# A change to a kernel

A Trainium2 kernel in raw Bass. Each change is traced through the code before it is run; then its result is given, and at the end why.

## The inputs

From the reference program:

~~~python
D_MODEL = 1024
BATCH = 1
SEQ = 256
DEPTH = 1
HEAD_DIM = 64
N_HEADS_SB = 8
N_HEADS_MOBA = 8
D_SB = N_HEADS_SB * HEAD_DIM
D_MOBA = N_HEADS_MOBA * HEAD_DIM
SB_Q_BLOCK = 128
MOBA_BLOCK = 256
MOBA_TOPK = 3
MOBA_Q_CHUNK = 16
REL_BUCKETS = 32
REL_MAX_DIST = 128
N_EXPERTS = 32
TOP_K = 4
D_EXPERT = D_MODEL
SWIGLU_LIMIT = 7.0
SWIGLU_ALPHA = 1.702
RMS_EPS = 1e-6
IN_SPLIT_POINTS = (D_SB, 2 * D_SB, 3 * D_SB, 3 * D_SB + D_MOBA, 3 * D_SB + 2 * D_MOBA, 3 * D_SB + 3 * D_MOBA, 3 * D_SB + 3 * D_MOBA + D_MODEL)
D_IN_PROJ = 3 * D_SB + 3 * D_MOBA + 2 * D_MODEL
kernel_name = "hybrid_stickbreak_moba_moe_block"
_gather_blocks = jax.vmap(jax.vmap(lambda blk, idx: blk[idx]))
_drawn_inputs = setup_inputs
def setup_inputs(seed: int = 0) -> dict:
    key = jax.random.key(seed)
    ks = jax.random.split(key, 15)
    f32 = jnp.float32
    nrm = lambda k, shape, s: jax.random.normal(k, shape, f32) * s
    return {
        "x": nrm(ks[0], (BATCH, SEQ, D_MODEL), 1.0),
        "norm_mix_g": 1.0 + nrm(ks[1], (DEPTH, D_MODEL), 0.02),
        "w_in": nrm(ks[2], (DEPTH, D_MODEL, D_IN_PROJ), D_MODEL ** -0.5),
        "w_proj_sb": nrm(ks[3], (DEPTH, D_SB, D_MODEL), D_SB ** -0.5),
        "w_proj_moba": nrm(ks[4], (DEPTH, D_MOBA, D_MODEL), D_MOBA ** -0.5),
        "w_out": nrm(ks[5], (DEPTH, D_MODEL, D_MODEL), D_MODEL ** -0.5),
        "rel_bias": nrm(ks[6], (REL_BUCKETS, N_HEADS_MOBA), 0.5),
        "norm_ffn_g": 1.0 + nrm(ks[7], (DEPTH, D_MODEL), 0.02),
        "w_router": nrm(ks[8], (DEPTH, D_MODEL, N_EXPERTS), D_MODEL ** -0.5),
        "b_router": nrm(ks[9], (DEPTH, N_EXPERTS), 0.01),
        "w_gate_up": nrm(ks[10], (DEPTH, N_EXPERTS, D_MODEL, 2 * D_EXPERT), D_MODEL ** -0.5),
        "b_gate_up": nrm(ks[11], (DEPTH, N_EXPERTS, 2 * D_EXPERT), 0.02),
        "w_down": nrm(ks[12], (DEPTH, N_EXPERTS, D_EXPERT, D_MODEL), D_EXPERT ** -0.5),
        "b_down": nrm(ks[13], (DEPTH, N_EXPERTS, D_MODEL), 0.02),
        "norm_final_g": 1.0 + nrm(ks[14], (D_MODEL,), 0.02),
    }
def setup_inputs(seed=0):
    import zlib
    import numpy as np
    out = dict(_drawn_inputs(seed))
    spreads = {}
    factors = {'b_gate_up': 5.383, 'b_down': 6.134, 'norm_final_g': 2.876}
    for name, (base, spread) in spreads.items():
        noise = np.random.default_rng([zlib.crc32(name.encode()), seed]).standard_normal(out[name].shape)
        drawn = base * np.exp(spread * noise) if base else spread * noise
        out[name] = __import__('jax').numpy.asarray(drawn.astype(out[name].dtype))
    for name, factor in factors.items():
        out[name] = (out[name] * factor).astype(out[name].dtype)
    return out
~~~

## The kernel

This version passes the check below. Parts that the changes do not touch are left out, as marked.

~~~python
from contextlib import ExitStack
import numpy as np
import concourse.bass as bass
from concourse import mybir
ALU = mybir.AluOpType
ACT = mybir.ActivationFunctionType
F32 = mybir.dt.float32
BF16 = mybir.dt.bfloat16
I32 = mybir.dt.int32
U32 = mybir.dt.uint32
AX_X = mybir.AxisListType.X
P = 128
HEAD_DIM = 64
REL_MAX_DIST = 128
TOP_K = 4
SWIGLU_LIMIT = 7.0
SWIGLU_ALPHA = 1.702
RMS_EPS = 1e-6
MASKED = -1.0e30
SLOTS = 64
def bucket_rows(buckets, width):
    dist = np.arange(width) - (P - 1)
    n = np.maximum(dist, 0)
    exact = buckets // 2
    ratio = np.log(np.maximum(n, 1).astype(np.float64) / exact) / np.log(REL_MAX_DIST / exact)
    large = np.minimum(exact + (ratio * (buckets - exact) + 1e-9).astype(np.int64), buckets - 1)
    bucket = np.where(n < exact, n, large)
    rows = (np.arange(buckets)[:, None] == bucket[None, :]) & (dist >= 0)[None, :]
    return rows.astype(np.float32)
def hybrid_layer(nc, x, norm_mix_g, w_in, w_proj_sb, w_proj_moba, w_out, rel_bias, norm_ffn_g,
                 w_router, b_router, w_gate_up, b_gate_up, w_down, b_down, norm_final_g,
                 bucket_onehot, out):
    D = x.shape[2]
    T = x.shape[1]
    NT = T // P
    KD = D // P
    HSB = w_proj_sb.shape[1] // HEAD_DIM
    HMB = w_proj_moba.shape[1] // HEAD_DIM
    NH = HSB + HMB
    HALF = D // 2
    E = w_router.shape[2]
    BUCKETS = rel_bias.shape[0]
    UW = bucket_onehot.shape[1]
    SCALE = HEAD_DIM ** -0.5
    GU = 4
    DN = 2
    DN0 = 2 * GU
    RING = DN0 + DN
    SLOT = 4 * D
    AHEAD = 7
    TURN = 6
    MIXED = 3
    CH = 512
    NCH = w_in.shape[2] // CH
    TRI = 3 * P
    assert NT == 2 and KD == 8 and HSB == 8 and HMB == 8 and NCH == 10 and E == 32 and CH == HALF
    Q_SB, K_SB, V_SB, Q_MB, K_MB, V_MB = range(6)
# ... lines 58 to 69 left out
    NU = len(units)
    PLACE = dict(enumerate((0, 1, 2, 3, 6, 8, 9, 0, 1, 2)))
    LAST_UNIT = {c: max(n for n, u in enumerate(units) if u[1] == c) for c in range(NCH)}
    ctx = ExitStack()
    with ctx:
        def sb(name, shape, dt=F32):
            return ctx.enter_context(nc.sbuf_tensor(name, shape, dt))
        def sem(name):
            return ctx.enter_context(nc.semaphore(name))
        bank = [ctx.enter_context(nc.psum_tensor(f"bank{i}", [P, 512], F32)) for i in range(8)]
        z_bank = [bank[2], bank[3], bank[4], bank[7]]
        o_bank = [bank[5], bank[6]]
        PAIRS = NH // 2
        SB_PAIRS = HSB // 2
        ring = sb("ring", [P, RING, SLOT])
        resid = sb("resid", [P, NT, D])
        values = ring[:, 4, 0:NT * D].rearrange("p (t d) -> p t d", t=NT)
        bias = ring[:, 4, NT * D:SLOT].rearrange("p (h n) -> p h n", h=HMB)
        yT = ring[:, 5, 0:NH // 2 * T].rearrange("p (k n) -> p k n", n=T)
        att_s, att_w = (ring[:, 5, NH // 2 * T + 2 * TRI * i:NH // 2 * T + 2 * TRI * (i + 1)]
                        .rearrange("p (b n) -> p b n", b=2) for i in range(2))
        att_a, att_e = (ring[:, 7, KD * T + 2 * TRI * i:KD * T + 2 * TRI * (i + 1)]
                        .rearrange("p (b n) -> p b n", b=2) for i in range(2))
        colsT = ring[:, 7, 0:KD * T].rearrange("p (k n) -> p k n", k=KD)
        qkT = sb("qkT", [P, 16, T])
        gates = sb("gates", [P, NT, 2 * D])
# ... lines 96 to 100 left out
        onehot = sb("onehot", [P, NT, SLOTS], BF16)
        scatter_w = sb("scatter_w", [P, NT, P])
        router_w = sb("router_w", [P, KD, E])
        ident = sb("ident", [P, P])
        neg_tri = sb("neg_tri", [P, P])
        neg_one = extra[:, 0:P]
        before = sb("before", [P, P], BF16)
        ones_bf = sb("ones_bf", [P, P], BF16)
        expert_row = sb("expert_row", [3 * E, E + 1], BF16)
        expert_sel = sb("expert_sel", [3 * E, SLOTS], BF16)
        grow = sb("grow", [2 * KD, P])
        gcol = sb("gcol", [P, 2 * KD])
        stat = sb("stat", [P, 64])
        rel_sb = sb("rel_sb", [BUCKETS, HMB])
        b_rout = sb("b_rout", [P, E])
        mx = sb("mx", [P, 2, 2])
        nmx = sb("nmx", [P, 2, 2])
        rs = sb("rs", [P, 2, 2])
        rr = sb("rr", [P, 2, 2])
        rout = sb("rout", [P, NT, E])
        selb = sb("selb", [P, NT, E], BF16)
        gate_w = sb("gate_w", [P, NT, E])
        pick = sb("pick", [P, NT, E])
        rank = sb("rank", [P, NT, E])
        share = sb("share", [P, NT, E])
        top = sb("top", [P, NT, 8])
        cnt_i = sb("cnt_i", [P, 1], I32)
        cnt_f = sb("cnt_f", [P, 1])
        rrow = sb("rrow", [P, T])
        gslot = sb("gslot", [P, KD // 4, 4])
        pieces = [qkT[:, 4 * i:4 * i + 4, :].bitcast(BF16).rearrange("p a b -> p (a b)")
                  .rearrange("p (t d) -> p t d", t=NT) for i in range(3)]
        gatesT = gates[:, :, :].rearrange("p t d -> p (t d)").rearrange("p (g n) -> p g n", n=T)
        gate_t = gates[:, 0, 0:CH]
        sig_t = gates[:, 0, CH:2 * CH]
        up_t = gates[:, 0, 2 * CH:3 * CH]
        h_t = gates[:, 0, 3 * CH:4 * CH]
        y_t = gates[:, 1, 0:CH]
        y_last = gates[:, 1, 3 * CH:4 * CH]
        xeT = gates[:, 1, CH:2 * CH].rearrange("p (k s) -> p k s", k=KD)
        down_one = [resid[:, :, :].rearrange("p t d -> p (t d)"), extra[:, :]]
        xeT_one = y_last.rearrange("p (k s) -> p k s", k=KD)
        hT = gates[:, 1, 2 * CH:3 * CH].rearrange("p (c s) -> p c s", c=4)
        gateT = rrow[0:E, :]
        hot_sb = att_w[0:BUCKETS, 0, :]
        u_sb = att_e[0:HMB, 0, :]
        bdown_sb = qkT[0:E, 12:16, :].rearrange("p a b -> p (a b)")
        hT_last = gate_t.rearrange("p (c s) -> p c s", c=4)
        res2 = [qkT[:, 12:16, :].rearrange("p a b -> p (a b)"), gates[:, 0, 0:D]]
        trash = [t.rearrange("p t n -> p (t n)").bitcast(BF16) for t in
                 (onehot_w[:, :, :], onehot_g[:, :, :], scatter_w[:, :, :])] + [rrow[:, :].bitcast(BF16)]
        gfin = ring[:, 2, 0:D]
        hT_raw = gates[:, 1, :].rearrange("p (k n) -> p k n", k=KD)
        rawT = qkT[:, 8:16, :]
        diag = [att_s[:, t, 0:P] for t in range(NT)]
        u_dram = nc.dram_tensor("u_scratch", (HMB, UW), F32, kind="Internal").ap()
        def chunk_w(c):
            u = PLACE[c]
            return ring[:, u, :].rearrange("p (k n) -> p k n", k=KD)
        def flat(u0, u1):
            return ring[:, u0:u1, :].rearrange("p a b -> p (a b)")
        wp_sb = flat(3, 4).rearrange("p (k n) -> p k n", k=4)
        wp_mb = flat(6, 7).rearrange("p (k n) -> p k n", k=4)
        wo_sb = flat(8, 10).rearrange("p (k n) -> p k n", k=KD)
        x_in = sem("x_in")
        x_in2 = sem("x_in2")
        small_in = sem("small_in")
        u_in = sem("u_in")
        late_in = sem("late_in")
        first_in = [sem(f"first_in{q}") for q in range(4)]
        chunk_in = [sem(f"chunk_in{c}") for c in range(NCH)]
        proj_in = sem("proj_in")
        wout_in = sem("wout_in")
        slot_in = [sem(f"slot_in{s}") for s in range(RING)]
        half_in = sem("half_in")
        half_used = sem("half_used")
        spare_in = sem("spare_in")
        extra_in = sem("extra_in")
        gfin_in = sem("gfin_in")
        last_in = [sem(f"last_in{q}") for q in range(4)]
        consts = sem("consts")
        consts2 = sem("consts2")
        gcol_ps = sem("gcol_ps")
        gcol_rd = sem("gcol_rd")
        u_ps = sem("u_ps")
        u_rd = sem("u_rd")
        u_out = sem("u_out")
        bias_in = sem("bias_in")
        ssq = sem("ssq")
        rms_var = sem("rms_var")
        rms_std = sem("rms_std")
        raw_rd = sem("raw_rd")
        diag_rd = sem("diag_rd")
        rrow_ps = sem("rrow_ps")
        rrow_rd = sem("rrow_rd")
        normed = sem("normed")
        trans_ps = sem("trans_ps")
        cols_rd = sem("cols_rd")
        cols_act = sem("cols_act")
        unit_ps = sem("unit_ps")
        unit_rd = sem("unit_rd")
        z_ps = sem("z_ps")
        ln_rd = sem("ln_rd")
        softplus = sem("softplus")
        keep_rd = sem("keep_rd")
        mid_ps = sem("mid_ps")
        weight_raw = sem("weight_raw")
        weights_rd = sem("weights_rd")
        probT_rd = sem("probT_rd")
        score_rd = sem("score_rd")
        prob_raw = sem("prob_raw")
        prob_rd = sem("prob_rd")
        pv_ps = sem("pv_ps")
        pv_rd = sem("pv_rd")
        sigm_rd = sem("sigm_rd")
        out_ps = sem("out_ps")
        merged = sem("merged")
        hres_rd = sem("hres_rd")
        logit_ps = sem("logit_ps")
        pexp = sem("pexp")
        routed = sem("routed")
        weighted = sem("weighted")
        rank_ps = sem("rank_ps")
        gateT_ps = sem("gateT_ps")
        gateT_rd = sem("gateT_rd")
        count_rd = sem("count_rd")
        piece_rd = sem("piece_rd")
        bgu_rd = sem("bgu_rd")
        gain_rd = sem("gain_rd")
        turn_ps = sem("turn_ps")
        turn_d = sem("turn_d")
        turn_a = sem("turn_a")
        rstd_rd = sem("rstd_rd")
        left_p = sem("left_p")
        left_d = sem("left_d")
        third_rd = sem("third_rd")
        onehot_rd = sem("onehot_rd")
        weighted_rd = sem("weighted_rd")
        sel_rd = sem("sel_rd")
        gathered = sem("gathered")
        xe_rd = sem("xe_rd")
        gu_used = sem("gu_used")
        dn_used = sem("dn_used")
        gate_rd = sem("gate_rd")
        open_ps = sem("open_ps")
        up_raw = sem("up_raw")
        sig_rd = sem("sig_rd")
        h_rd = sem("h_rd")
        hT_ps = sem("hT_ps")
        hT_rd = sem("hT_rd")
        gT_ps = sem("gT_ps")
        gT_rd = sem("gT_rd")
        y_rd = sem("y_rd")
        scattered = sem("scattered")
        dve_step = sem("dve_step")
        act_step = sem("act_step")
        pool_step = sem("pool_step")
        pass_step = sem("pass_step")
        spread_rd = sem("spread_rd")
# ... lines 260 to 264 left out
        out_done = sem("out_done")
        block = ctx.enter_context(nc.Block())
        def most_tokens(eng):
            eng.wait_ge(count_rd, 1)
            return eng.value_load(cnt_i[0:1, 0:1], min_val=0, max_val=T)
        def more_passes(eng, body, largest):
            with eng.If(largest > SLOTS):
                with eng.Fori(1, T // SLOTS) as r:
                    with eng.If(largest > r * SLOTS):
                        body(r)
        @block.sync
        def _(sp):
            xt = x[0].rearrange("(t p) d -> p t d", p=P)
            def load_chunk(c):
                sp.dma_start(chunk_w(c), w_in[0].rearrange("(k p) n -> p k n", p=P)[:, :, c * CH:(c + 1) * CH]
                             ).then_inc(chunk_in[c], 16)
            sp.dma_start(resid[:, 0, :], xt[:, 0, :]).then_inc(x_in, 16)
            sp.dma_start(resid[:, 1, :], xt[:, 1, :]).then_inc(x_in2, 16)
            rows0 = w_in[0].rearrange("(k p) n -> p k n", p=P)
            for q in range(4):
                sp.dma_start(chunk_w(0)[:, 2 * q:2 * q + 2, :], rows0[:, 2 * q:2 * q + 2, 0:CH]).then_inc(first_in[q], 16)
            for c in range(1, AHEAD):
                load_chunk(c)
            sp.wait_ge(u_rd, 1)
            sp.dma_start(u_dram, u_sb[:, :]).then_inc(u_out, 16)
            sp.wait_ge(u_out, 16)
            sp.dma_start(bias[:, :, :], bass.AP(tensor=u_dram.tensor, offset=0, ap=[[1, P], [UW, HMB], [1, T]])
                         ).then_inc(bias_in, 16)
            for c in range(AHEAD, NCH):
                sp.wait_ge(unit_ps, LAST_UNIT[c - AHEAD] + 1)
                load_chunk(c)
            for c, w, src in ((3, wp_sb, w_proj_sb), (4, wp_mb, w_proj_moba)):
                sp.wait_ge(unit_ps, LAST_UNIT[c] + 1)
                sp.dma_start(w, src[0].rearrange("(k p) n -> p k n", p=P)).then_inc(proj_in, 16)
            sp.wait_ge(unit_ps, max(LAST_UNIT[5], LAST_UNIT[6]) + 1)
            sp.dma_start(wo_sb, w_out[0].rearrange("(k p) n -> p k n", p=P)).then_inc(wout_in, 16)
            gu = w_gate_up[0].rearrange("e (h p r) n -> e h p (r n)", p=P, r=4)
            dn = w_down[0].rearrange("e (s p r) n -> e s p (r n)", p=P, r=4)
            def rows_of(src, e, q):
                return src[e, q] if isinstance(e, int) else src[bass.ds(e, 1), q].rearrange("o p n -> p (o n)")
            def load_gu(e, base, s):
                part = slice(s % 2 * SLOT, (s % 2 + 1) * SLOT)
                sp.dma_start(ring[:, base + s, :], rows_of(gu, e, s // 2)[:, part]).then_inc(slot_in[base + s], 16)
            def load_gu_pair(e, base, h):
                sp.dma_start(flat(base + 2 * h, base + 2 * h + 2), rows_of(gu, e, h)).then_inc(slot_in[base + 2 * h], 16)
            def load_dn(e, q):
                sp.dma_start(ring[:, DN0 + q, :], rows_of(dn, e, q)).then_inc(slot_in[DN0 + q], 16)
            sp.wait_ge(unit_ps, LAST_UNIT[7] + 1)
            load_gu(0, 0, 0)
            sp.wait_ge(unit_ps, LAST_UNIT[8] + 1)
            load_gu(0, 0, 1)
            sp.wait_ge(unit_ps, NU)
            load_gu(0, 0, 2)
            sp.wait_ge(pv_ps, PAIRS)
            load_gu(1, GU, 0)
            load_gu(1, GU, 3)
            sp.wait_ge(out_ps, KD)
            load_gu(0, 0, 3)
            sp.wait_ge(out_ps, 2 * KD)
            load_gu(1, GU, 1)
            load_gu(1, GU, 2)
            sp.dma_start(extra[:, :], dn[1, 0][:, 2 * D:4 * D]).then_inc(extra_in, 16)
            sp.wait_ge(out_ps, 2 * KD + 4)
            for q in range(DN):
                load_dn(0, q)
            def load_gate_up(e, base, done, ss=range(GU)):
                for s in ss:
                    sp.wait_ge(gu_used, (e + done) * GU + (s + 1 - 2 * GU))
                    load_gu(e, base, s)
            def load_gate_up_wide(e, base, done, hs=range(2)):
                for h in hs:
                    sp.wait_ge(gu_used, (e + done) * GU + (2 * h + 2 - 2 * GU))
                    load_gu_pair(e, base, h)
            def load_down(e, done, qs=range(DN)):
                for q in qs:
                    sp.wait_ge(dn_used, (e + done) * DN + (q + 1 - DN))
                    load_dn(e, q)
            def last_down(done):
                sp.wait_ge(gu_used, (E - 2 + done) * GU + DN)
                sp.dma_start(ring[:, 0, :], dn[E - 1, 0]).then_inc(last_in[0], 16)
                sp.dma_start(ring[:, 1, 0:2 * D], dn[E - 1, 1][:, 0:2 * D]).then_inc(last_in[1], 16)
                sp.wait_ge(gu_used, (E - 2 + done) * GU + DN + 1)
                for j in (2, 3):
                    sp.dma_start(ring[:, 1, j * D:(j + 1) * D], dn[E - 1, 1][:, j * D:(j + 1) * D]).then_inc(last_in[j], 16)
            def experts(done):
                if isinstance(done, int):
                    sp.wait_ge(start_rd, 2 * NT)
                    sp.dma_start(down_one[0], dn[1, 0][:, 0:2 * D]).then_inc(spare_in, 16)
                    sp.wait_ge(half_used, 1)
                    sp.dma_start(ring[:, 0, 0:2 * D], rows_of(gu, 2, 0)[:, 0:2 * D]).then_inc(half_in, 16)
                    sp.wait_ge(gu_used, 1)
                    sp.dma_start(ring[:, 0, 2 * D:4 * D], rows_of(gu, 2, 0)[:, 2 * D:4 * D]).then_inc(slot_in[0], 16)
                    load_gate_up(2, 0, done, range(1, GU))
                    load_gate_up(3, GU, done)
                    load_down(1, done, range(1, DN))
                    sp.wait_ge(dn_used, 1)
                    load_dn(2, 0)
                else:
                    load_gate_up(2, 0, done)
                    load_gate_up(3, GU, done)
                    load_down(1, done)
                load_gate_up(4, 0, done)
                load_down(2, done, range(1, DN) if isinstance(done, int) else range(DN))
                load_gate_up(5, GU, done)
                load_down(3, done)
                load_gate_up(6, 0, done)
                load_down(4, done)
                with sp.Fori(2, TURN) as i:
                    load_gate_up_wide(i * 2 + 3, GU, done)
                    load_down(i * 2 + 1, done)
                    load_gate_up_wide(i * 2 + 4, 0, done)
                    load_down(i * 2 + 2, done)
                with sp.Fori(TURN, TURN + MIXED) as i:
                    load_gate_up_wide(i * 2 + 3, GU, done, range(0, 1))
                    load_down(i * 2 + 1, done)
                    load_gate_up_wide(i * 2 + 3, GU, done, range(1, 2))
                    load_gate_up_wide(i * 2 + 4, 0, done, range(0, 1))
                    load_down(i * 2 + 2, done)
                    load_gate_up_wide(i * 2 + 4, 0, done, range(1, 2))
                with sp.Fori(TURN + MIXED, E // 2 - 3) as i:
                    load_down(i * 2 + 1, done)
                    load_gate_up_wide(i * 2 + 3, GU, done)
                    load_down(i * 2 + 2, done)
                    load_gate_up_wide(i * 2 + 4, 0, done)
                load_down(E - 5, done)
                load_gate_up(E - 3, GU, done)
                load_down(E - 4, done)
                load_gate_up(E - 2, 0, done)
                load_down(E - 3, done)
                load_gate_up(E - 1, GU, done, range(0, 2))
                load_down(E - 2, done, range(0, 1))
                load_gate_up(E - 1, GU, done, range(2, GU))
                load_down(E - 2, done, range(1, DN))
                last_down(done)
            def another_pass(r):
                sp.wait_ge(dn_used, r * (E * DN))
                load_gate_up(0, 0, r * E)
                load_gate_up(1, GU, r * E)
                load_down(0, r * E)
                experts(r * E)
            experts(0)
            more_passes(sp, another_pass, most_tokens(sp))
            sp.dma_start(gfin, norm_final_g.rearrange("(o d) -> o d", o=1).to_broadcast([P, D])).then_inc(gfin_in, 16)
            for n in (1, 0, 2):
                sp.wait_ge(out_rd[n], 1)
                half = slice(n % 2 * CH, (n % 2 + 1) * CH)
                sp.dma_start(out[0].rearrange("(t p) d -> p t d", p=P)[:, n // 2, half], resid[:, n // 2, half]
                             ).then_inc(out_done, 16)
            sp.wait_ge(out_done, 16 * 2 * NT)
        @block.gpsimd
        def _(pool):
            steps = [0]
            def link(ins):
                steps[0] += 1
                ins.then_inc(pool_step, 1)
                pool.wait_ge(pool_step, steps[0])
            link(nc.gpsimd.memset(ident[:, :], 0.0))
            nc.gpsimd.affine_select(out=ident[:, :], in_=ident[:, :], compare_op=ALU.not_equal, fill=1.0, base=0,
                                    pattern=[[-1, P]], channel_multiplier=1).then_inc(consts, 1)
            nc.gpsimd.memset(neg_one[:, :], -1.0).then_inc(consts, 1)
            link(nc.gpsimd.memset(neg_tri[:, :], -1.0))
            nc.gpsimd.affine_select(out=neg_tri[:, :], in_=neg_tri[:, :], compare_op=ALU.is_ge, fill=0.0, base=0,
                                    pattern=[[-1, P]], channel_multiplier=1).then_inc(consts, 1)
            nc.gpsimd.memset(ones_bf[:, :], 1.0).then_inc(consts2, 1)
            link(nc.gpsimd.memset(before[:, :], 1.0))
            nc.gpsimd.affine_select(out=before[:, :], in_=before[:, :], compare_op=ALU.is_gt, fill=0.0, base=0,
                                    pattern=[[1, P]], channel_multiplier=-1).then_inc(consts2, 1)
            nc.gpsimd.iota(slot_no[:, :, :], pattern=[[0, 2 * NT], [1, SLOTS]], base=1, channel_multiplier=0,
                           allow_small_or_imprecise_dtypes=True).then_inc(consts2, 1)
            link(nc.gpsimd.memset(expert_row[:, :], 0.0))
            for a in range(3):
                ins = nc.gpsimd.affine_select(out=expert_row[:, :], in_=expert_row[:, :], compare_op=ALU.not_equal,
                                              fill=1.0, base=-a * E, pattern=[[-1, E + 1]], channel_multiplier=1)
                if a < 2:
                    link(ins)
            link(ins)
            def diagonal(t):
                return t.rearrange("p (b c) -> p b c", b=3)[:, 0:3:2, :]
            def mask(t, ready):
                nc.gpsimd.affine_select(out=diagonal(t), in_=diagonal(t), compare_op=ALU.is_gt, fill=0.0, base=0,
                                        pattern=[[0, 2], [1, P]], channel_multiplier=-1).then_inc(ready, 1)
            for p in range(SB_PAIRS + 1):
                for b in range(2):
                    if p >= 1:
                        pool.wait_ge(weight_raw, 2 * (p - 1) + b + 1)
                        mask(att_w[:, b, :], weights_rd)
                for b in range(2):
                    if p < SB_PAIRS:
                        pool.wait_ge(softplus, 2 * p + b + 1)
                        mask(att_s[:, b, :], keep_rd)
            def scaled_rows(t, cols):
                link(nc.gpsimd.tensor_scalar(res2[t][:, cols], resid[:, t, cols], stat[:, 32 + t:33 + t], None, ALU.mult))
            def left_over(i, t, cols, done):
                pool.wait_ge(piece_rd, done)
                nc.gpsimd.tensor_tensor(res2[t][:, cols], res2[t][:, cols], pieces[i][:, t, cols], ALU.subtract
                                        ).then_inc(left_p, 1)
                pool.wait_ge(left_p, 2 * t + i + 1)
            pool.wait_ge(rstd_rd, 1)
            scaled_rows(0, slice(0, D))
            left_over(0, 0, slice(0, D), 1)
            left_over(1, 0, slice(0, D), 2)
            def experts(done):
                with pool.Fori(0, E) as e:
                    pool.wait_ge(gathered, e + (done + 1))
                    nc.gpsimd.tensor_copy(expert_sel[:, :], expert_row[:, bass.ds(e, 1)].to_broadcast([3 * E, SLOTS])
                                          ).then_inc(sel_rd, 1)
            experts(0)
            more_passes(pool, lambda r: experts(r * E), most_tokens(pool))
        @block.scalar
        def _(act):
            steps = [0]
            def link(ins):
                steps[0] += 1
                ins.then_inc(act_step, 1)
                act.wait_ge(act_step, steps[0])
            def columns(half):
                for k in (4 * half + 2, 4 * half + 3):
                    act.wait_ge(trans_ps, 2 * (k // 2) + 2)
                    nc.scalar.activation(rawT[:, k, :], bank[2 + k // 2][:, (k % 2) * T:(k % 2) * T + T], ACT.Copy,
                                         scale=gcol[:, k:k + 1]).then_inc(cols_act, 1)
            def squares(t, col):
                nc.scalar.activation(values[:, t, :], resid[:, t, :], ACT.Square,
                                     accum_out=stat[:, col + t:col + t + 1]).then_inc(ssq, 1)
# ... lines 488 to 528 left out
            def mark(ins):
                steps[0] += 1
                ins.then_inc(act_step, 1)
                return steps[0]
# ... lines 533 to 572 left out
            def square_part(n):
                act.wait_ge(hres_rd, n + 1)
                nc.scalar.activation(trash[n], resid[:, n // 2, n % 2 * CH:(n % 2 + 1) * CH],
                                     ACT.Square, accum_out=stat[:, 8 + n:9 + n]).then_inc(ssq, 1)
            def turned(n):
                act.wait_ge(turn_ps, n + 1)
                k, t = 4 * (n % 2) + 2, n // 2
                nc.scalar.activation(hT_raw[:, k:k + 2, t * P:(t + 1) * P],
                                     bank[5 + 2 * (n % 2)][:, 0:2 * P].rearrange("p (k n) -> p k n", k=2), ACT.Copy
                                     ).then_inc(turn_a, 1)
            def root(t):
                act.wait_ge(rms_var, 2 + t)
                nc.scalar.activation(stat[:, 14 + t:15 + t], stat[:, 12 + t:13 + t], ACT.Sqrt, scale=1.0 / D
                                     ).then_inc(rms_std, 1)
            def first_piece(t, cols):
                act.wait_ge(rstd_rd, t + 1)
                nc.scalar.activation(pieces[0][:, t, cols], resid[:, t, cols], ACT.Copy, scale=stat[:, 32 + t:33 + t]
                                     ).then_inc(piece_rd, 1)
            def next_piece(i, t, cols, left, done):
                act.wait_ge(left, done)
                nc.scalar.activation(pieces[i][:, t, cols], res2[t][:, cols], ACT.Copy).then_inc(piece_rd, 1)
            def start_rows(n, opened):
                act.wait_ge(open_ps, opened)
                nc.scalar.activation(bank[n][:, :], resid[:, n // 2, n % 2 * CH:(n % 2 + 1) * CH], ACT.Copy
                                     ).then_inc(start_rd, 1)
            low, high = slice(0, CH), slice(CH, D)
            square_part(0)
            turned(0)
            square_part(1)
            root(0)
            first_piece(0, slice(0, D))
            turned(1)
            square_part(2)
            next_piece(1, 0, slice(0, D), left_p, 1)
            turned(2)
            next_piece(2, 0, slice(0, D), left_p, 2)
            act.wait_ge(piece_rd, 3)
            act.dma_start(bdown_sb, b_down[0]).then_inc(late_in, 16)
# ... lines 611 to 626 left out
            def token_weights(g, to=scatter_w):
                act.wait_ge(gT_ps, g + 1)
                nc.scalar.activation(stat[:, 61:62], stat[:, 6:7], ACT.Sigmoid)
                nc.scalar.activation(to[:, :, :], bank[7][:, 0:T].rearrange("p (t s) -> p t s", t=NT),
                                     ACT.Copy).then_inc(gT_rd, 1)
            def hidden_columns(g, to=hT):
                act.wait_ge(hT_ps, g + 1)
                nc.scalar.activation(to[:, :, :], bank[7][:, :].rearrange("p (c s) -> p c s", c=4), ACT.Copy
                                     ).then_inc(hT_rd, 1)
            def gate_sigmoid(g):
                act.wait_ge(gate_rd, g + 1)
                nc.scalar.activation(sig_t, gate_t, ACT.Sigmoid, scale=SWIGLU_ALPHA).then_inc(sig_rd, 1)
            def expert_rows(g, to=y_t, at=6):
                act.wait_ge(dn_used, g * DN + DN)
                nc.scalar.activation(to, bank[at][:, :], ACT.Copy).then_inc(y_rd, 1)
            def experts(done, first):
# ... lines 643 to 655 left out
                token_weights(done + (E - 1), onehot_w)
                hidden_columns(done + (E - 1), hT_last)
                expert_rows(done + (E - 2))
                expert_rows(done + (E - 1), y_last, 5)
            largest = most_tokens(act)
            experts(0, True)
            def another_pass(r):
                experts(r * E, False)
                act.wait_ge(scattered, r * NT + NT)
                nc.scalar.activation(stat[:, 55:56], stat[:, 6:7], ACT.Copy)
            more_passes(act, another_pass, largest)
            nc.scalar.activation(stat[:, 56:57], stat[:, 6:7], ACT.Sqrt)
            def last_squares(n):
                nc.scalar.activation(qkT[:, 2 * n:2 * n + 2, :], bank[n][:, :].rearrange("p (k n) -> p k n", k=2), ACT.Square,
                                     accum_out=stat[:, 20 + n:21 + n]).then_inc(ssq, 1)
            def last_root(t):
                act.wait_ge(rms_var, 4 + t)
                nc.scalar.activation(stat[:, 26 + t:27 + t], stat[:, 24 + t:25 + t], ACT.Sqrt, scale=1.0 / D
                                     ).then_inc(rms_std, 1)
# ... lines 675 to 690 left out
        def _(dve):
            steps = [0]
            V = nc.vector
            def link(ins):
                steps[0] += 1
                ins.then_inc(dve_step, 1)
                dve.wait_ge(dve_step, steps[0])
            def variance(col, squared, n):
                dve.wait_ge(ssq, squared)
                V.tensor_scalar(stat[:, col + 2:col + 4], stat[:, col:col + 2], 1.0 / D, RMS_EPS, ALU.mult, ALU.add
                                ).then_inc(rms_var, 1)
                dve.wait_ge(rms_std, n)
                link(V.reciprocal(stat[:, col + 6:col + 8], stat[:, col + 4:col + 6]))
            def columns(half):
                for k in (4 * half, 4 * half + 1):
                    dve.wait_ge(trans_ps, 2 * (k // 2) + 2)
                    V.tensor_scalar(rawT[:, k, :], bank[2 + k // 2][:, (k % 2) * T:(k % 2) * T + T], gcol[:, k:k + 1],
                                    None, ALU.mult).then_inc(cols_rd, 1)
            def first_units(us):
                for u in us:
                    kind, c, j = units[u]
                    dve.wait_ge(unit_ps, u + 1)
                    V.scalar_tensor_tensor(out=qkT[:, u, :], in0=bank[u % 2][:, 0:T], scalar=SCALE if c == Q_SB else 1.0,
                                           in1=rrow[:, :], op0=ALU.mult, op1=ALU.mult).then_inc(unit_rd, 1)
# ... lines 715 to 791 left out
            def add_rows(n):
                dve.wait_ge(out_ps, 2 * KD + n + 1)
                part = resid[:, n // 2, n % 2 * CH:(n % 2 + 1) * CH]
                V.tensor_tensor(part, part, bank[n][:, :], ALU.add).then_inc(hres_rd, 1)
            def turned(n):
                dve.wait_ge(turn_ps, n + 1)
                k, t = 4 * (n % 2), n // 2
                V.tensor_copy(hT_raw[:, k:k + 2, t * P:(t + 1) * P],
                              bank[4 + 2 * (n % 2)][:, 0:2 * P].rearrange("p (k n) -> p k n", k=2)).then_inc(turn_d, 1)
            def spread(t):
                dve.wait_ge(ssq, 2 + 2 * (t + 1))
                V.scalar_tensor_tensor(out=stat[:, 12 + t:13 + t], in0=stat[:, 8 + 2 * t:9 + 2 * t], scalar=D * RMS_EPS,
                                       in1=stat[:, 9 + 2 * t:10 + 2 * t], op0=ALU.add, op1=ALU.add).then_inc(rms_var, 1)
                dve.wait_ge(rms_std, 2 + t)
                V.reciprocal(stat[:, 32 + t:33 + t], stat[:, 14 + t:15 + t]).then_inc(rstd_rd, 1)
# ... lines 807 to 828 left out
            choose(1)
            def left_over(half, done):
                cols = slice(half * CH, (half + 1) * CH)
                dve.wait_ge(piece_rd, done)
                V.scalar_tensor_tensor(out=res2[1][:, cols], in0=resid[:, 1, cols], scalar=stat[:, 33:34],
                                       in1=pieces[0][:, 1, cols], op0=ALU.mult, op1=ALU.subtract).then_inc(left_d, 1)
            def third_piece(half, done):
                cols = slice(half * CH, (half + 1) * CH)
                dve.wait_ge(piece_rd, done)
                V.tensor_tensor(pieces[2][:, 1, cols], res2[1][:, cols], pieces[1][:, 1, cols], ALU.subtract
                                ).then_inc(third_rd, 1)
# ... lines 840 to 846 left out
            def count():
                link(V.reduce_max(cnt_f[:, :], bank[2][:, NT * E:NT * E + E], AX_X))
                V.tensor_copy(cnt_i[:, :], cnt_f[:, :]).then_inc(count_rd, 1)
            def weigh():
                dve.wait_ge(pexp, NT)
                link(V.tensor_tensor(share[:, :, :], share[:, :, :], selb[:, :, :], ALU.mult))
                link(V.reduce_sum(stat[:, 18:20], share[:, :, :], AX_X))
                link(V.reciprocal(stat[:, 34:36], stat[:, 18:20]))
                V.tensor_tensor(gate_w[:, :, :], share[:, :, :],
                                stat[:, 34:36].rearrange("p (t o) -> p t o", o=1).to_broadcast([P, NT, E]), ALU.mult
                                ).then_inc(weighted, 1)
                return most_tokens(dve)
            def start_rows(n):
                V.tensor_copy(bank[n][:, :], resid[:, n // 2, n % 2 * CH:(n % 2 + 1) * CH]).then_inc(start_rd, 1)
            def one_hots(col):
                return V.tensor_tensor(onehot[:, :, :], slot_no[:, :, 0:SLOTS],
                                       rank[:, :, bass.ds(col, 1)].to_broadcast([P, NT, SLOTS]), ALU.is_equal)
            def take(bank7, to):
                return V.tensor_tensor(to, bank7.rearrange("p (k s) -> p k s", k=KD),
                                       gslot[:, :, :].rearrange("p s (r o) -> p (s r) o", o=1)
                                       .to_broadcast([P, KD, SLOTS]), ALU.mult)
            def slot_weights(e, done):
                V.tensor_tensor(onehot_w[:, :, :], slot_no[:, :, :],
                                rank[:, :, bass.ds(e, 1)].to_broadcast([P, NT, P]), ALU.is_equal
                                ).then_inc(spread_rd, 1)
                dve.wait_ge(spread_rd, e + (done + 1))
                V.tensor_tensor(onehot_g[:, :, :], onehot_w[:, :, :],
                                gate_w[:, :, bass.ds(e, 1)].to_broadcast([P, NT, P]), ALU.mult
                                ).then_inc(weighted_rd, 1)
# ... lines 876 to 889 left out
            def next_tokens(e, done, to=xeT):
                dve.wait_ge(gathered, e + (done + 1))
                take(bank[7][:, :], to).then_inc(xe_rd, 1)
            def first_hidden():
                dve.wait_ge(gu_used, GU)
                V.tensor_scalar(gate_t, bank[4][:, :], SWIGLU_LIMIT, None, ALU.min).then_inc(gate_rd, 1)
                dve.wait_ge(up_raw, 1)
                V.tensor_scalar(up_t, up_t, SWIGLU_LIMIT, -SWIGLU_LIMIT, ALU.min, ALU.max).then_inc(pass_step, 1)
                dve.wait_ge(sig_rd, 1)
                V.tensor_tensor(sig_t, sig_t, gate_t, ALU.mult).then_inc(pass_step, 1)
                dve.wait_ge(pass_step, 2)
                V.scalar_tensor_tensor(out=h_t, in0=up_t, scalar=1.0, in1=sig_t, op0=ALU.add, op1=ALU.mult
                                       ).then_inc(h_rd, 1)
# ... lines 903 to 940 left out
            def last_spread(t):
                dve.wait_ge(ssq, 8 + 2 * t)
                V.scalar_tensor_tensor(out=stat[:, 24 + t:25 + t], in0=stat[:, 20 + 2 * t:21 + 2 * t],
                                       scalar=D * RMS_EPS, in1=stat[:, 21 + 2 * t:22 + 2 * t], op0=ALU.add, op1=ALU.add
                                       ).then_inc(rms_var, 1)
            def last_rstd(t):
                dve.wait_ge(rms_std, 4 + t)
                V.reciprocal(stat[:, 28 + t:29 + t], stat[:, 26 + t:27 + t]).then_inc(last_rstd_rd, 1)
                dve.wait_ge(last_rstd_rd, t + 1)
            def gain(n):
                half = slice(n % 2 * CH, (n % 2 + 1) * CH)
                V.tensor_tensor(resid[:, n // 2, half], bank[n][:, :], gfin[:, half], ALU.mult).then_inc(gained, 1)
            dve.wait_ge(scattered, 1)
            dve.wait_ge(gfin_in, 16)
# ... lines 955 to 969 left out
        def _(pe):
# ... lines 971 to 983 left out
            def column(k):
                pe.wait_ge(cols_act if (k // 2) % 2 else cols_rd, 2 * (k // 4) + k % 2 + 1)
            def mean_row():
                pe.wait_ge(diag_rd, 2)
                pe.wait_ge(gcol_rd, 1)
                for t in range(NT):
                    ins = mm(bank[6][:, t * P:(t + 1) * P], neg_one[:, :], diag[t], start=True, stop=True)
                ins.then_inc(rrow_ps, 1)
            def bias_rows():
                pe.wait_ge(u_in, 32)
                mm(bank[7][0:HMB, 0:UW], rel_sb[:, :], hot_sb[:, :], start=True, stop=True).then_inc(u_ps, 1)
# ... lines 995 to 1108 left out
            def out_rows(n, ks):
                t, c = divmod(n, 2)
                for k in ks:
                    if n == 0:
                        pe.wait_ge(merged, max(2 * KD - 3, KD + k + 1))
                    ins = mm(bank[n][:, :], gatesT[:, k, t * P:(t + 1) * P], wo_sb[:, k, c * CH:(c + 1) * CH],
                             start=k == 0, stop=k == KD - 1)
                if ks[-1] == KD - 1:
                    ins.then_inc(out_ps, 1)
# ... lines 1118 to 1138 left out
            def keep_clock(times):
                for _ in range(times):
                    mm(bank[4][:, 0:T], ident[:, :], slot_no[:, :, :], start=True, stop=True)
            def open_rows(n):
                c0 = (E, E, 3 * E, 0)[n]
                mm(bank[n][:, c0:CH], ones_bf[0:3 * E, :], bgu[:, c0:CH], start=n == 3, stop=True,
                   skip_group_check=True).then_inc(open_ps, 1)
# ... lines 1146 to 1192 left out
            def gather(count):
                pe.wait_ge(onehot_rd, count)
                for k in range(KD):
                    for i in range(3):
                        for t in range(NT):
                            n = i * NT + t
                            ins = mm(bank[7][:, k * SLOTS:(k + 1) * SLOTS], pieces[i][:, t, 4 * P * (k // 4) + k % 4:4 * P * (k // 4 + 1):4],
                                     onehot[:, t, :], start=n == 0, stop=n == 3 * NT - 1)
                ins.then_inc(gathered, 1)
            def scatter_tile(t, weights, y):
                for c in range(2):
                    r = slice(SLOTS * c, SLOTS * (c + 1))
                    ins = mm(bank[2 * t + c][:, :], weights[r, t, :], y[r, :], start=False, stop=True,
                             skip_group_check=True)
                return ins
            def gate_up(g, ks, base, uses, odd=None, xe=xeT):
                if ks[0] == 0:
                    pe.wait_ge(sel_rd, g + 1)
                    pe.wait_ge(xe_rd, g + 1)
                    for i in range(2):
                        for c in range(2):
                            mm(bank[4 + i][SLOTS * c:SLOTS * (c + 1), :], expert_sel[:, :],
                               bgu[:, i * D + c * CH:i * D + (c + 1) * CH], start=True, stop=False)
                for k in ks:
                    if k % 4 == 0:
                        pe.wait_ge(slot_in[base + k // 2], uses * 16)
                    elif k % 2 == 0 and odd is not None:
                        pe.wait_ge(slot_in[base + k // 2], (odd if k % 4 == 2 else uses) * 16)
                    for i in range(2):
                        for c in range(2):
                            n0 = (k % 2) * 2 * D + i * D + c * CH
                            ins = mm(bank[4 + i][SLOTS * c:SLOTS * (c + 1), :], xe[:, k, :],
                                     ring[:, base + k // 2, n0:n0 + CH], start=False, stop=k == KD - 1)
                    if k % 2 == 1:
                        ins.then_inc(gu_used, 1)
                    elif isinstance(g, int) and g == 0 and k == 0:
                        ins.then_inc(half_used, 1)
            def scatter_rows(g):
                pe.wait_ge(y_rd, g + 1)
                pe.wait_ge(gT_rd, g + 1)
                for t in range(NT):
                    scatter_tile(t, scatter_w, y_t)
            def last_scatters(g):
                pe.wait_ge(y_rd, g)
                pe.wait_ge(gT_rd, g + 1)
                scatter_tile(0, scatter_w, y_t)
                pe.wait_ge(y_rd, g + 1)
                scatter_tile(0, onehot_w, y_last).then_inc(scattered, 1)
                scatter_tile(1, scatter_w, y_t)
                scatter_tile(1, onehot_w, y_last).then_inc(scattered, 1)
            def weight_columns(g):
                pe.wait_ge(weighted_rd, g + 1)
                for t in range(NT):
                    ins = tp(bank[7][:, t * P:(t + 1) * P], onehot_g[:, t, :], ident[:, :])
                ins.then_inc(gT_ps, 1)
            def hidden_columns(g):
                pe.wait_ge(h_rd, g + 1)
                for c in range(4):
                    ins = tp(bank[7][:, c * P:(c + 1) * P], h_t[:, c::4], ident[:, :])
                ins.then_inc(hT_ps, 1)
            def down_rows(s, place, js, ready, uses, columns=hT, to=6):
                pe.wait_ge(ready, uses * 16)
                for j in js:
                    k = 4 * s + j
                    rows = columns[:, j, SLOTS * s:SLOTS * s + SLOTS]
                    for c in range(2):
                        ins = mm(bank[to][SLOTS * c:SLOTS * (c + 1), :], rows,
                                 ring[:, place, j * D + c * CH:j * D + (c + 1) * CH], start=k == 0, stop=k == KD - 1)
                return ins
            def down(g, uses, ss=range(DN), fewer=1):
                pe.wait_ge(hT_rd, g + 1)
                for s in ss:
                    down_rows(s, DN0 + s, range(4), slot_in[DN0 + s], uses - fewer if s == 0 else uses
                              ).then_inc(dn_used, 1)
            def down_one_rows():
                pe.wait_ge(hT_rd, 2)
                for j in range(4):
                    if j == 0:
                        pe.wait_ge(spare_in, 16)
                    if j == 2:
                        pe.wait_ge(extra_in, 16)
                    part = down_one[j // 2]
                    for c in range(2):
                        n0 = j % 2 * D + c * CH
                        ins = mm(bank[6][SLOTS * c:SLOTS * (c + 1), :], hT[:, j, 0:SLOTS], part[:, n0:n0 + CH],
                                 start=j == 0, stop=False)
                ins.then_inc(dn_used, 1)
                down(1, 2, range(1, DN))
            def last_down(g, uses):
                pe.wait_ge(hT_rd, g + 1)
                down_rows(0, 0, range(4), last_in[0], uses, hT_last, 5).then_inc(dn_used, 1)
                down_rows(1, 1, range(0, 2), last_in[1], uses, hT_last, 5)
                down_rows(1, 1, range(2, 3), last_in[2], uses, hT_last, 5)
                down_rows(1, 1, range(3, 4), last_in[3], uses, hT_last, 5).then_inc(dn_used, 1)
            def expert(g, scatters, more, base, gu_uses, dn_uses, odd=None, xe=xeT, fewer=1, one=False):
                gate_up(g, (0, 1), base, gu_uses, odd, xe)
                if scatters:
                    scatter_rows(g - 2)
                weight_columns(g - 1)
                gate_up(g, (2, 3), base, gu_uses, odd, xe)
                pe.wait_ge(gT_rd, g)
                hidden_columns(g - 1)
                gate_up(g, (4, 5), base, gu_uses, odd, xe)
                pe.wait_ge(hT_rd, g)
                if more:
                    gather(g + 2)
                gate_up(g, (6, 7), base, gu_uses, odd, xe)
                if scatters:
                    pe.wait_ge(y_rd, g - 1)
                if one:
                    down_one_rows()
                else:
                    down(g - 1, dn_uses, fewer=fewer)
            def last_expert(g, gu_uses, dn_uses, odd):
                gate_up(g, (0, 1), GU, gu_uses, odd)
                scatter_rows(g - 2)
                weight_columns(g - 1)
                gate_up(g, (2, 3), GU, gu_uses, odd)
                pe.wait_ge(gT_rd, g)
                hidden_columns(g - 1)
                pe.wait_ge(y_rd, g - 1)
                down(g - 1, dn_uses, range(0, 1))
                gate_up(g, (4, 5, 6, 7), GU, gu_uses, odd)
                weight_columns(g)
                down_rows(1, DN0 + 1, range(0, 3), slot_in[DN0 + 1], dn_uses)
                pe.wait_ge(gT_rd, g + 1)
                hidden_columns(g)
                down_rows(1, DN0 + 1, range(3, 4), slot_in[DN0 + 1], dn_uses).then_inc(dn_used, 1)
            def down_bias(n):
                t, c = divmod(n, 2)
                mm(bank[n][:, :], gateT[:, t * P:(t + 1) * P], bdown_sb[:, c * CH:(c + 1) * CH],
                   start=False, stop=True, skip_group_check=True)
            def experts(done, r):
                passes = 0 if r is None else r
                gu_before, dn_before = passes * (E // 2), passes * (E - 1)
                if r is None:
                    first_gather()
                else:
                    gather(done + 1)
                gate_up(done, (0, 1, 2, 3, 4), 0, gu_before + 1, 5 * passes + 1)
                gather(done + 2)
                if r is None:
                    pe.wait_ge(weighted, 1)
                    for t in range(NT):
                        ins = tp(bank[6][0:E, t * P:(t + 1) * P], gate_w[:, t, :], ident[:, :])
                    ins.then_inc(gateT_ps, 1)
                gate_up(done, (5, 6, 7), 0, gu_before + 1, 5 * passes + 1)
                if r is None:
                    pe.wait_ge(gateT_rd, 1)
                    pe.wait_ge(late_in, 16 * 7)
                    pe.wait_ge(start_rd, 2 * NT)
                    down_bias(0)
                    pe.wait_ge(gate_rd, 1)
                    pe.wait_ge(up_raw, 1)
                    expert(1, False, True, GU, gu_before + 1, dn_before + 1, 5 * passes + 1, xeT_one, fewer=0)
                else:
                    expert(done + 1, False, True, GU, gu_before + 1, dn_before + 1, 5 * passes + 1)
                if r is None:
                    pe.wait_ge(start_rd, 2 * NT)
                    pe.wait_ge(half_in, 16)
                expert(done + 2, True, True, 0, gu_before + 2, dn_before + 2, 5 * passes + 2, one=r is None)
                expert(done + 3, True, True, GU, gu_before + 2, dn_before + 3, 5 * passes + 2)
                if r is None:
                    for n in range(1, 2 * NT):
                        down_bias(n)
                expert(done + 4, True, True, 0, gu_before + 3, dn_before + 4, 5 * passes + 3)
                expert(done + 5, True, True, GU, gu_before + 3, dn_before + 5, 5 * passes + 3)
                expert(done + 6, True, True, 0, gu_before + 4, dn_before + 6, 5 * passes + 4)
                with pe.Fori(3, E // 2 - 2) as i:
                    expert(i * 2 + (done + 1), True, True, GU, i + (gu_before + 1), i * 2 + (dn_before + 1))
                    expert(i * 2 + (done + 2), True, True, 0, i + (gu_before + 2), i * 2 + (dn_before + 2))
                expert(done + (E - 3), True, True, GU, gu_before + E // 2 - 1, dn_before + (E - 3), 5 * passes + 4)
                expert(done + (E - 2), True, True, 0, gu_before + E // 2, dn_before + (E - 2), 5 * passes + 5)
                last_expert(done + (E - 1), gu_before + E // 2, dn_before + (E - 1), 5 * passes + 5)
                last_down(done + (E - 1), passes + 1)
                last_scatters(done + (E - 1))
            experts(0, None)
            more_passes(pe, lambda r: experts(r * E, r), most_tokens(pe))
_INS = ['x', 'norm_mix_g', 'w_in', 'w_proj_sb', 'w_proj_moba', 'w_out', 'rel_bias', 'norm_ffn_g', 'w_router',
        'b_router', 'w_gate_up', 'b_gate_up', 'w_down', 'b_down', 'norm_final_g']
def kernel(**inputs):
    import concourse.bacc as _bacc
    from concourse.bass_utils import run_bass_kernel_spmd as _run
    nc = _bacc.Bacc("TRN2", target_bir_lowering=False, num_devices=1, dynamic_dma_scratch_size=1024)
    arrays, args = {}, []
    held = {n: np.ascontiguousarray(inputs[n]) for n in _INS}
    held["bucket_onehot"] = bucket_rows(32, 3 * P)
    for name, a in held.items():
        arrays[f"in_{name}_dram"] = a
        args.append(nc.dram_tensor(f"in_{name}_dram", a.shape, mybir.dt.from_np(a.dtype), kind="ExternalInput").ap())
    out = nc.dram_tensor("out_0_dram", (1, 256, 1024), F32, kind="ExternalOutput").ap()
    hybrid_layer(nc, *args, out)
    r = _run(nc, [arrays], core_ids=[0])
    return r.results[0]["out_0_dram"]
~~~

## The check

Each version is built for the chip and then run in the instruction-level simulator with its race detector on. The run must end, and the outputs must be finite and agree with the reference within bounds. A version can fail by a data race, a semaphore race, a deadlock, NaN or inf, wrong values, a read of memory that it has not written, or a refusal by the build. The simulator fills memory that was never written with NaN and refuses most reads of bytes that still belong to an earlier tile.

## Change 1, to the kernel above

~~~diff
--- before.py
+++ after.py
@@ -177,6 +177,7 @@
         spare_in = sem("spare_in")
         extra_in = sem("extra_in")
         gfin_in = sem("gfin_in")
+        lead_in = sem("lead_in")
         last_in = [sem(f"last_in{q}") for q in range(4)]
         consts = sem("consts")
         consts2 = sem("consts2")
@@ -341,7 +342,9 @@
                     load_dn(e, q)
             def last_down(done):
                 sp.wait_ge(gu_used, (E - 2 + done) * GU + DN)
-                sp.dma_start(ring[:, 0, :], dn[E - 1, 0]).then_inc(last_in[0], 16)
+                for h in range(2):
+                    half = slice(2 * D * h, 2 * D * (h + 1))
+                    sp.dma_start(ring[:, 0, half], dn[E - 1, 0][:, half]).then_inc(last_in[0] if h == 0 else lead_in, 16)
                 sp.dma_start(ring[:, 1, 0:2 * D], dn[E - 1, 1][:, 0:2 * D]).then_inc(last_in[1], 16)
                 sp.wait_ge(gu_used, (E - 2 + done) * GU + DN + 1)
                 for j in (2, 3):
@@ -391,10 +394,8 @@
                 load_down(E - 4, done)
                 load_gate_up(E - 2, 0, done)
                 load_down(E - 3, done)
-                load_gate_up(E - 1, GU, done, range(0, 2))
-                load_down(E - 2, done, range(0, 1))
-                load_gate_up(E - 1, GU, done, range(2, GU))
-                load_down(E - 2, done, range(1, DN))
+                load_gate_up(E - 1, GU, done)
+                load_down(E - 2, done)
                 last_down(done)
             def another_pass(r):
                 sp.wait_ge(dn_used, r * (E * DN))
@@ -1280,7 +1281,8 @@
                 down(1, 2, range(1, DN))
             def last_down(g, uses):
                 pe.wait_ge(hT_rd, g + 1)
-                down_rows(0, 0, range(4), last_in[0], uses, hT_last, 5).then_inc(dn_used, 1)
+                down_rows(0, 0, range(0, 2), last_in[0], uses, hT_last, 5)
+                down_rows(0, 0, range(2, 4), lead_in, uses, hT_last, 5).then_inc(dn_used, 1)
                 down_rows(1, 1, range(0, 2), last_in[1], uses, hT_last, 5)
                 down_rows(1, 1, range(2, 3), last_in[2], uses, hT_last, 5)
                 down_rows(1, 1, range(3, 4), last_in[3], uses, hT_last, 5).then_inc(dn_used, 1)
@@ -1310,10 +1312,10 @@
                 gate_up(g, (2, 3), GU, gu_uses, odd)
                 pe.wait_ge(gT_rd, g)
                 hidden_columns(g - 1)
+                gate_up(g, (4, 5, 6, 7), GU, gu_uses, odd)
+                weight_columns(g)
                 pe.wait_ge(y_rd, g - 1)
                 down(g - 1, dn_uses, range(0, 1))
-                gate_up(g, (4, 5, 6, 7), GU, gu_uses, odd)
-                weight_columns(g)
                 down_rows(1, DN0 + 1, range(0, 3), slot_in[DN0 + 1], dn_uses)
                 pe.wait_ge(gT_rd, g + 1)
                 hidden_columns(g)
~~~

### Trace

1. The diff, hunk by hunk.
 - `lead_in = sem("lead_in")`: one new semaphore.
 - SP `last_down`: the load of `ring[:, 0, :]` splits into halves `0:2D` and `2D:4D`. The first increments `last_in[0]`, the second `lead_in`.
 - SP `experts` tail: `load_gate_up(E - 1, GU, done)` now runs for all four slots, then `load_down(E - 2, done)` for both.
 - PE `last_down`: rows 0,1 wait on `last_in[0]`, rows 2,3 on `lead_in`. Bank 5 is written and `dn_used` still rises once.
 - PE `last_expert`: `gate_up(g, (4, 5, 6, 7))` and `weight_columns(g)` move above the `y_rd` wait and `down(g - 1, dn_uses, range(0, 1))`. Banks 4, 5, 6 and 7, with `hT_rd`, `gT_ps` and `weighted_rd`, are touched.

2. Split load, with D = 1024 and SLOT = 4096. h=0 writes elements 0:2048 and h=1 writes 2048:4096, so slot 0 is covered once. `down_rows` reads `j * D + c * CH`: j=0,1 reach 2047, and j=2,3 read 2048:4095. Each half is read behind its own full 16. In a later pass `uses` is `passes + 1`, and each semaphore gains 16 per pass, so the thresholds match. The name `lead_in` is created before both uses. One DMA per semaphore per pass also avoids the mixed partial counts that arise when two in-flight DMAs share a semaphore.

3. Is ring slot 0 free at the split load? The wait is `(E - 2 + done) * GU + DN` = 30*4+2 = 122. Expert 30 uses base 0 and raises `gu_used` to 121 after k=1 and 122 after k=3. Slots 0 and 1 are therefore both consumed at 122. The load is safe.

4. Accumulation in bank 5. `start=k == 0` holds only for j=0 of the first call, and calls for j=2,3 keep `start=False`. Per column half, the order k=0..7 is unchanged. The `dn_used` increment stays on the last matmul of k=3. The total per expert remains 2.

5. Can the new SP order deadlock? `load_gate_up(31)` waits for 124+s+1-8 = 117, 118, 119, 120, all raised by `gate_up(29)`. `load_down(30)` waits for 60+q-1 = 59 and 60, raised by `down(29)` at the end of `expert(30)`. PE reaches that `down(29)` without needing the loads of expert 31. `last_expert` then needs `slot_in[4..7]`, issued before the down waits, and `slot_in[8]`, issued once `dn_used` is 59. `last_down` waits for 122, already reached in `gate_up(30)`. No cycle appears. The middle loops on SP are unchanged.

6. Bank 6 in `last_expert(31)`. `scatter_rows(29)` waits `y_rd` 30 near the top, and the moved `pe.wait_ge(y_rd, g - 1)` asks for the same 30. ACT has copied out the result of `down(29)` before `down(30)` starts bank 6. The moved wait still stands directly before that write.

7. Banks 4 and 5 with the earlier `gate_up(31, (4,5,6,7))`. It continues the accumulation begun by k=0..3 of the same expert. Nothing restarts these banks between, since `down` writes bank 6 and `hidden_columns` bank 7. The ring waits on slots 6 and 7 are intact: k=4 and k=6 both wait. `xeT` is still the operand acquired under `xe_rd` 32.

8. Bank 7 in the old order at g=31: `hidden_columns(30)` transposes `h_t` into `bank[7][:, 0:512]` and raises `hT_ps` to 31. ACT `hidden_columns(30)` reads all of bank 7 into `hT` and raises `hT_rd` to 31. Then `down(30, ..., range(0, 1))` began with `pe.wait_ge(hT_rd, g + 1)`, which is 31. Only afterwards did `weight_columns(31)` overwrite `bank[7][:, 0:256]`. That wait belonged to the block that has moved.

9. Bank 7 in the new order. After `hidden_columns(30)` come `gate_up(31, (4,5,6,7))`, whose waits are `slot_in[6]` and `slot_in[7]`, and then `weight_columns(31)`, whose wait is `weighted_rd` 32. The `hT_rd` 31 wait is met only later, inside `down(30)`. Do the slot waits imply it? SP issues those loads after `gu_used` 119 and 120, events from expert 29 that precede the transposes. They imply nothing about the ACT read. The `sel_rd` and `xe_rd` waits occur only for `ks[0] == 0`, before `hidden_columns(30)`.

10. Does `weighted_rd` 32 imply it? The increment is DVE's in `slot_weights(31)`, which writes `onehot_w`, waits `spread_rd` on itself, then writes `onehot_g`. Neither printed wait involves ACT's hidden copy. The caller is in the left-out part of `experts`. An indirect order would need DVE to wait, before `slot_weights(31)`, on an ACT increment issued after `hidden_columns(30)`, such as `sig_rd` of expert 31. The printed lines show no such order. The inputs of `slot_weights` (`rank`, `gate_w`) do not need expert 31's projections, so it may run early.

11. The other bank 7 users, for comparison. `expert` has `pe.wait_ge(hT_rd, g)` explicitly before `gather(g + 2)`, the next bank 7 write there. At g=30 that wait is 30 and covers `hidden_columns(29)` only. In `last_expert`, `weight_columns(30)` to `hidden_columns(30)` is guarded by `gT_rd` 31, and `weight_columns(31)` to `hidden_columns(31)` by `gT_rd` 32. The one handover now lacking a printed guard is `hidden_columns(30)` to `weight_columns(31)`.

12. Consequence. ACT reads bank 7 on 128 partitions while PE may write columns 0:256 of it. The sixteen intervening gate/up matmuls make an overlap less likely in time, but order nothing. The Trainium skill on PSUM says that two engines touching one bank and quadrant at once collide, and that the guard should be a semaphore per bank. `hT` columns could also pick up transposed weights.

13. Other buffers. `hT` itself is read only in `down_rows`, still behind `hT_rd` 31. `token_weights(31)` goes to `onehot_w`, leaving `scatter_w` of expert 30 for `last_scatters`. ACT's tail order, `token_weights(31)`, `hidden_columns(31)`, `expert_rows(30)`, `expert_rows(31)`, still matches PE's production order, so no hang follows.

14. Weighing. The load split and SP reordering close by counts. The moved `down` took the sole printed wait separating ACT's read of bank 7 from `weight_columns(31)`. Only an unseen DVE dependence could restore it. The forecast is a data race on bank 7 between the ACT hidden copy for expert 30 and the PE transposes for expert 31.

Verdict before the run: it fails with a data race (chance of passing: 29 in 100).

### Result

The version failed with a data race.

~~~text
PsumBankConflict: PSUM bank conflict (core 0): PE WRITE(bank7) and the earlier Activation READ(bank7) both use PSUM bank 7, partitions 0-31, and nothing orders them: the earlier instruction is Activation instruction #286 and engine PE is only synchronized with Activation instructions through #285.
Prior Instruction I-1477 : ACT Activation wait:S[hT_ps]>=31 out=[dt.float32@gates_set+3072:[[4096, 128], [1, 512]]] in=[dt.float32@bank7_set:[[512, 128], [1, 512]], 0, 1, 0] func=ActivationFunctionType.Copy  update:S[hT_rd]++1
Current Instruction I-4398 :  PE Matmult wait:S[weighted_rd]>=32 out=[dt.float32@bank7_set:[[512, 128], [1, 128]]] in=[dt.float32@ident_set:[[128, 128], [1, 128]], dt.float32@onehot_g_set:[[256, 128], [1, 128]]] start_tensor_calc=True stop_tensor_calc=True is_transpose=True tile_size=(128, 128) tile_position=(0, 0) 
~~~

## Trying a fix

Steps 8 and 9 found this fault. The PE write of `bank7` waiting `weighted_rd` 32 is `weight_columns(31)`; the Activation read, #286, waiting `hT_ps` 31, is `hidden_columns(30)`. PE must wait for `hT_rd` 31 before that write, directly above `weight_columns(g)`, so the moved order stays.

~~~diff
--- before.py
+++ after.py
@@ -1314,4 +1314,5 @@
                 hidden_columns(g - 1)
                 gate_up(g, (4, 5, 6, 7), GU, gu_uses, odd)
+                pe.wait_ge(hT_rd, g)
                 weight_columns(g)
                 pe.wait_ge(y_rd, g - 1)
~~~

At g = 31 the new wait asks for `hT_rd` 31, raised by exactly the Activation read named in the message, so the transposes follow it. PE has already issued `hidden_columns(30)`, whose `hT_ps` 31 lets that copy run, and the copy needs nothing from the later matmuls, so no deadlock follows. The count is `done + 31` in later passes too. The remaining risk is an order in left-out DVE or ACT lines that relied on the earlier `down`. Chance of passing: 85 in 100.

The patched version passed the check.

The run confirms that the added wait closes the `bank7` race and that the moved `down` passes with it; it was not run on a chip. The patch cures the fault and adds only the order needed: the transposes of `weight_columns(31)` can no longer overlap the Activation copy. The split load and the SP order stay. The forecast's remaining risk was a guess at left-out DVE or ACT lines, and the run showed no fault there.

## Why change 1 failed

The deciding rule is that of the PSUM page of the Trainium skill: accesses by two engines to one bank × quadrant need a semaphore between them. Before the change, the wait inside `down(g - 1, dn_uses, range(0, 1))` gave that order. On a chip the hazard is real: a TensorE write and a ScalarE read meeting there raise `PSUM_COLLISION`, and the read mostly returns wrong data.

The trace in hindsight. The forecast before the first run was right, and by the right cause. Steps 8 and 9 decided it. Step 13 is false in "`hT` itself is read only in `down_rows`": `down_one_rows` also reads `hT[:, j, 0:SLOTS]`, behind `pe.wait_ge(hT_rd, 2)`; the finding is untouched. Step 10 left open a DVE dependence in lines left out; the message settles that none orders the pair. The recounts that carry the rest hold: 122 in step 3, 117 to 120 with 59 and 60 in step 5, and the sixteen matmuls in step 12.

To carry over. When a block is moved later on an engine, list the waits inside its helpers and check whether work that now precedes it uses a PSUM bank or other memory that those waits guarded, even if the block itself does not touch that memory.
